# A change to a kernel

A Trainium2 kernel in raw Bass. Each change is traced through the code before it is run; then its result is given, and at the end why.

## The inputs

From the reference program:

~~~python
D_MODEL = 1024
BATCH = 1
SEQ = 512
DEPTH = 2
N_MIXERS = 2
N_A_LAYERS = (DEPTH + 1) // 2
N_B_LAYERS = DEPTH // 2
HG_EXPAND = 128
HG_HEADS = D_MODEL // HG_EXPAND
HG_KDIM = HG_EXPAND
HG_VDIM = D_MODEL // HG_HEADS
HG_CHUNK = 32
ATT_HEAD_DIM = 128
ATT_HEADS = D_MODEL // ATT_HEAD_DIM
DILATED_GROUPS = ((128, 1), (512, 4), (2048, 16))
N_GROUPS = len(DILATED_GROUPS)
ATT_QKV_COLS = N_GROUPS * 3 * ATT_HEADS * ATT_HEAD_DIM
ROPE_THETA = 500000.0
ROPE_DIM = ATT_HEAD_DIM // 4
D_FF = -(-(8 * D_MODEL) // (3 * 256)) * 256
NORM_EPS = 1e-6
ATT_HEADS_2 = 8
ATT_KV_HEADS = 2
ATT_HEAD_DIM_2 = 64
ATT_GROUP = ATT_HEADS_2 // ATT_KV_HEADS
WINDOW = 128
ATT_BLOCK = 128
ROPE_DIM_2 = ATT_HEAD_DIM_2 // 4
M_HEADS = 4
M_QK_DIM = 64
M_V_DIM = 128
M_CHUNK = 64
D_FF_2 = 4 * D_MODEL
EPS = 1e-6
ATT_Q_W = ATT_HEADS_2 * ATT_HEAD_DIM_2
ATT_KV_W = ATT_KV_HEADS * ATT_HEAD_DIM_2
M_QK_W = M_HEADS * M_QK_DIM
M_V_W = M_HEADS * M_V_DIM
D_IN = sum(IN_WIDTHS)
def setup_inputs(seed=0):
    out = dict(first_inputs(seed))
    for name, value in second_inputs(seed + 1).items():
        if name != "x":
            out[name + "_2"] = value
    return out
def setup_inputs(seed=0):
    import zlib
    import numpy as np
    out = dict(_drawn_inputs(seed))
    spreads = {}
    factors = {'norm_mix_2': 6.487,
     'att_q_norm_2': 8.0,
     'att_k_norm_2': 8.0,
     'att_sinks_2': 34.363,
     'm_head_norm_2': 8.0,
     'norm_ffn_2': 3.713}
    for name, (base, spread) in spreads.items():
        noise = np.random.default_rng([zlib.crc32(name.encode()), seed]).standard_normal(out[name].shape)
        drawn = base * np.exp(spread * noise) if base else spread * noise
        out[name] = jnp.asarray(drawn.astype(out[name].dtype))
    for name, factor in factors.items():
        out[name] = (out[name] * factor).astype(out[name].dtype)
    return out
~~~

## The kernel

This version passes the check below. Parts that the changes do not touch are left out, as marked.

~~~python
import concourse.bass as bass
import numpy as np
from concourse import mybir
from contextlib import ExitStack
F32 = mybir.dt.float32
F32R = mybir.dt.float32r
BF16 = mybir.dt.bfloat16
U16 = mybir.dt.uint16
I32 = mybir.dt.int32
ACT = mybir.ActivationFunctionType
ALU = mybir.AluOpType
AX = mybir.AxisListType.X
P = 128
S = 512
D = 1024
KT = D // P
TB = S // P
# ... lines 18 to 20 left out
ATT_HEADS, GROUPS = 8, 3
# ... lines 22 to 33 left out
def constants():
# ... lines 35 to 68 left out
    a_, r_ = np.arange(32), np.arange(4)
    tok = (4 * a_[None, :] + r_[:, None]).reshape(-1)
    qt, qa = tok[:, None], np.tile(a_, 4)[:, None]
    same4 = (qa - a_[None, :]) % 4 == 0
    dil = []
    for i in range(TB):
        keys = np.arange(-P if i else 0, P)[None, :]
        ok1 = np.concatenate([np.ones((P, 32 * i), bool), a_[None, :] <= qa], 1)
        ok2 = ok1 & np.tile(same4, (1, i + 1))
        dil += [n((keys <= qt) & (keys >= qt - P)), n(ok1), n(ok2)]
# ... lines 79 to 88 left out
    at, where = 0, {}
# ... lines 90 to 96 left out
    def take(self, sem, n=1):
        self.seen[sem] = self.seen.get(sem, 0) + n
        self.eng.wait_ge(sem, self.seen[sem])
# ... lines 100 to 103 left out
    def give(self, ins, sem, n=1):
        ins.then_inc(sem, n)
        self.given[sem] = self.given.get(sem, 0) + n
# ... lines 107 to 110 left out
def gemm_plan():
# ... lines 112 to 116 left out
    def ffn1(l):
        for half, n in enumerate(FF1_TILES):
# ... lines 119 to 123 left out
    add("at_v", 6, KT, "act")
# ... lines 125 to 140 left out
        g.update(c0=c, t0=t, inner0=inner, mine=freed[g["evictor"]], other=freed["dve" if g["evictor"] == "act" else "act"])
# ... lines 142 to 146 left out
def build(nc, a, out, where1, where2, where3, stop=None):
# ... lines 148 to 156 left out
    with ctx:
        hT = sb("hT", [P, KT, S])
        yT = sb("yT", [P, KT, S])
        with ExitStack() as room:
            junk, n_tokens = sb("squares_of_x", [P, TB, D], F32, room), sb("x_normed", [P, TB, D], F32, room)
# ... lines 162 to 180 left out
        with ExitStack() as room:
            hg_q, hg_f, hg_g = (sb(n, [P, 8, S], F32, room) for n in ("hg_q", "hg_f", "hg_g"))
            hg_v = sb("hg_v", [P, TB, D], F32, room)
# ... lines 184 to 188 left out
        with ExitStack() as room:
            at_v = sb("at_v", [P, TB, GROUPS * D], F32, room)
            at_qk = sb("at_qk", [P, 2, 2 * GROUPS, S], F32, room)
        with ExitStack() as room:
            gate = sb("gate", [P, 16, S], F32, room)
            with ExitStack() as sub:
# ... lines 195 to 197 left out
                with ExitStack() as sub2:
                    z_q = sb("z_q", [P, 4, S], F32, sub2)
                    z_v = sb("z_v", [P, TB, P], F32, sub2)
# ... lines 201 to 213 left out
        att_p, att_pt = [tmp[:, 0, :], tmp[:, 1, :]], [tmp[:, 2, :], tmp[:, 3, :]]
        att_o, att_rot = [tmp[:, 4, 0:P], tmp[:, 4, P:2 * P]], tmp[0:32, 5:7, :]
        win_p, win_pt = [tmp[:, 4, :], tmp[:, 5, :]], [tmp[:, 6, :], tmp[:, 7, :]]
# ... lines 217 to 221 left out
        X = ctx.enter_context(nc.psum_tensor("X", [P, 4, 512], F32))
# ... lines 223 to 245 left out
        hs = {k: sem("hgrn_" + k) for k in ("logs", "sums", "decays", "ready", "scores", "masked", "k_end", "k_end_transposed", "k_end_copied", "updates",
                                            "states", "output", "squares", "std", "normed", "transposed", "scaled", "done")}
        ms = {k: sem("mlstm_" + k) for k in ("softplus", "rows", "rows_exp", "rows_upper", "rows_split", "columns", "columns_copied", "k_transposed", "k_copied", "exponents", "weights_exp",
                                             "q_alone", "k_end", "scores", "decay", "weights", "q_decayed", "updates", "states",
                                             "output", "squares", "variance", "std", "normed", "transposed", "done")}
        ws = {k: sem("window_" + k) for k in ("q_squares", "k_squares", "q_sums", "k_sums", "q_std", "k_std", "q_scaled", "q_rotated", "k_rotated", "k_ready",
                                              "scores", "maximum", "weights", "normalized", "transposed", "copied", "output", "done", "sinks")}
        s_gate = sem("gates_ready")
        at = {k: sem("attention_" + k) for k in ("rotated", "scores", "maximum", "weights", "transposed", "copied",
                                                 "output", "scaled", "output_transposed", "done")}
# ... lines 256 to 258 left out
        mk = lambda k, lo, hi: masks[:, where3[k][0] + lo:where3[k][0] + hi].bitcast(BF16)
        identb = mk("identb", 0, P)
        rhs_a, rows_b = tmp[:, 0, 0:P], tmp[:, 0, P:2 * P]
        flat = lambda t: t.rearrange("p a s -> p (a s)")
        x_view = flat(yT[:, :, :]).rearrange("p (b n) -> p b n", b=TB)
        Xf = flat(X[:, :, :])
        u_full = flat(n_tokens[:, :, :]).rearrange("p (k s) -> p k s", k=KT)
        out_view = X[:, 2:4, :].rearrange("p b (i c) -> p (b i) c", c=256)
        banks, banksf = (X, G), (Xf, flat(G[:, :, :]))
        LBC, HNG, MHN = 104, 112, 120
        NMIX, NFFN, QN, KN = 64, 80, 96, 98
        A1, C1, A2, C2 = 0, 8, 16, 24
        blk = lambda j: slice(j * P, (j + 1) * P)
        PASSES = ((0, 0), (0, 1), (1, 0))
        SUM_COLS = 96
        sums_of = lambda bank: bank[:, 0:TB * SUM_COLS].rearrange("p (j c) -> p j c", c=SUM_COLS)
        z_run = lambda *parts: [(sum(n for _, n in parts[:i]), first, n) for i, (first, n) in enumerate(parts)]
        Z_COLUMNS = (z_run((Z["q_a"], 512)), z_run((Z["k_a"], P), (Z["o_m"], P), (Z["q_m"], 256)), z_run((Z["k_m"], 512)),
                     z_run((Z["v_m"] + 256, 256), (Z["v_a"], P), (Z["if"], 2 * M_HEADS)), z_run((Z["o_m"] + P, 3 * P)))
        ATT_TILES, ATT_TICKS = ATT_HEADS * TB, 24
        def att_width(i):
            return (256 if i else P), 32 * (i + 1)
        def att_mask(i):
            lo = sum(sum(att_width(j)) + 32 * (j + 1) for j in range(i))
            return lo, lo + att_width(i)[0] + 64 * (i + 1)
        def att_start(t):
# ... lines 285 to 291 stand in the diff
        Z_TICKS, ZG_TICK, BR_TICK = 80, 40, 72
        WIN_UNITS = 2 * SW_HEADS
        def z_tick(T):
            if T < ZG_TICK:
                return "z", T // 8, T % 8 // 4, T % 4
            if T < BR_TICK:
                return "zg", (T - ZG_TICK) // 8, T % 8 // 4, T % 4
            return "br", (T - BR_TICK) // 4, 0, T % 4
        def z_ended(T):
            if not 8 <= T - 1 < Z_TICKS:
                return None
            kind, b, s, m = z_tick(T - 1)
            return (kind, b, m) if kind == "br" or s == 1 else None
        M_SPLIT = {BR_TICK + 3: (4, 5), BR_TICK + 7: (6,), Z_TICKS + 4: (7,)}
        def win_start(u):
            return 26 + 2 * u
        def win_at(T, after):
            return [u for u in range(WIN_UNITS) if win_start(u) + after == T]
        def head_start(h):
            return 62 + 4 * h
        def heads_at(T, after):
            return [h for h in range(M_HEADS) if head_start(h) + after == T]
        def keys_of(i):
            return (i - 1, i) if i else (0,)
        def m_bank(c):
            return (2, c // 2) if c % 2 else (c // 6, c // 2 % 3)
# ... lines 318 to 340 left out
        TAILS = {"hg_out": "ffn_in00", "ffn_out01": "at_v", "at_out": "ffn_in10", "ffn_out11": "z0",
                 "mo0": "ff_in00", "ff_out01": "z1", "mo1": "ff_in10"}
        HEADS = set(TAILS.values())
        half = [slice(0, 256), slice(256, 512)]
# ... lines 345 to 350 left out
        def summed_tile(name, b, m):
            if name in HEADS and b == 0 and name != "at_v":
# ... lines 353 to 385 left out
        def source(name, s, b, k0, k1):
            rows = lambda w: w.rearrange("(t p) n -> p t n", p=P)[:, k0:k1, :]
            one = lambda w, n=512, off=0: [(0, rows(w)[:, :, bass.ds(b * 512 + off, n)])]
            if name == "hg":
                kind, hf = HG[b]
                return [(0, rows(a["hgrn_w_in"][0])[:, :, bass.ds(D * "qfvg".index(kind) + 512 * hf, 512)])]
# ... lines 392 to 395 left out
            if name == "at_v":
                return [(0, rows(a["attn_w_in"][0])[:, :, (b // 2) * 3 * D + 2 * D + (b % 2) * 512:][:, :, 0:512])]
# ... lines 398 to 425 left out
        def _(sp):
# ... lines 427 to 441 left out
            for p, b in enumerate(FIRST_ADA):
# ... lines 443 to 455 left out
            for name in order:
                g = plan[name]
                if name == "at_v":
# ... lines 459 to 496 left out
        def _(act):
# ... lines 498 to 530 left out
            def norm_tail(name):
# ... lines 532 to 550 left out
                def deviation(hf, bank):
                    n.take(s_sqd)
                    j = slice(2 * hf, 2 * hf + 2)
                    n.give(sc.activation(rstd[:, 0, j], sums_of(X[:, bank, :])[:, j, 0], ACT.Sqrt, bias=EPS, scale=1.0 / D), s_std)
# ... lines 555 to 557 left out
                def sum_squares(hf, i):
# ... lines 559 to 562 left out
                    k = slice(4 + 2 * i, 6 + 2 * i)
# ... lines 564 to 571 left out
                def y_scale(k, cols):
                    n.give(sc.activation(yT[:, k, cols], yT[:, k, cols], ACT.Identity, scale=mix[:, c0 + 8 + k:c0 + 9 + k]), s_yout)
                def new_h_squares(hf, i):
# ... lines 575 to 578 left out
                    k = slice(4 + 2 * i, 6 + 2 * i)
# ... lines 580 to 620 left out
                else:
                    n.own(s_first)
                    sum_squares(0, 0)
                    y_scale(0, slice(0, 512))
                    y_scale(1, slice(0, 512))
                    sum_squares(0, 1)
                    y_scale(2, slice(0, 512))
                    deviation(0, 0)
                    y_scale(3, slice(0, 512))
# ... lines 630 to 676 left out
            n.give(sc.activation(rstd[:, 0, :], stat[:, 0:TB], ACT.Sqrt, bias=EPS, scale=1.0 / D), st["std"])
# ... lines 678 to 703 left out
            def hgrn(T):
                Dc, Di = (lambda h: hg_g[:, h % 4, :]), (lambda h: hg_g[:, 4 + h % 4, :])
                for hf in range(2):
                    four = slice(4 * hf, 4 * hf + 4)
# ... lines 708 to 730 left out
                for h in hg_at(T, 3):
                    n.take(hs["output"])
# ... lines 733 to 753 left out
                    hgrn(T)
                    if T < HG_TICKS and T % 4 == 2:
                        split("hg", T // 8, T % 8 // 4)
                    if T == 61:
                        act.wait_ge(s_inner, plan["hg"]["inner0"] + plan["hg"]["blocks"])
                        hg_upper(range(4))
                act.wait_ge(s_tile, plan["hg_out"]["t0"])
                hg_upper(range(4, KT))
            def hg_upper(ks):
                for k in ks:
                    n.take(hs["done"])
                    n.give(sc.copy(u_hi[:, k, :], hg_g[:, k, :]), s_uhi)
            def attention(T):
                for t in att_at(T, 2):
                    i, w0 = t % TB, att_width(t % TB)[0]
                    act.wait_ge(at["transposed"], t + 1)
                    nb, pt = w0 // P, att_pt[t % 2]
                    if i < TB - 1:
                        sc.copy(pt[:, 0:w0], X[:, 2, 0:w0])
                        ins = sc.copy(pt[0:32 * (i + 1), w0:w0 + 256], X[0:32 * (i + 1), 2, w0:w0 + 256])
                    else:
                        ins = sc.copy(pt, X[:, 2, :])
                    ins.then_inc(at["copied"], 1)
                for t in att_at(T, 1):
                    w = sum(att_width(t % TB)) + 32 * (t % TB + 1)
                    act.wait_ge(at["maximum"], t + 1)
# ... lines 780 to 786 stand in the diff
                        sc.copy(yT[:, h, :].rearrange("p (i a r) -> p i a r", i=TB, r=4), X[:, 3, :].rearrange("p (i r a) -> p i a r", i=TB, r=4)).then_inc(at["done"], 1)
                        n.made(at["done"], 1)
            def attention_tick(T):
                attention(T)
                p, tau = divmod(T - 1, ATT_TICKS)
                b, s, m = tau // 8, tau % 8 // 4, tau % 4
                if 0 <= p < 4 and s == 1:
                    g = plan[f"at_qk{p}"]
                    par, place = att_place(b, m)
                    if p:
                        act.wait_ge(at["scores"], 8 * p - 4 + 4 * par)
                    evicted(g, b, m, lambda: sc.copy(at_qk[:, par, place, :], G[:, m, :]))
                p, tau = divmod(T, ATT_TICKS)
                b, s, m = tau // 8, tau % 8 // 4, tau % 4
                if p < 4 and m == 2:
                    split(f"at_qk{p}", b, s)
                ks = {93: range(0, 4), 100: range(4, 6), 107: range(6, 7), att_last: range(7, 8)}.get(T, ())
                if T == 93:
                    act.wait_ge(s_inner, plan["at_qk3"]["inner0"] + plan["at_qk3"]["blocks"])
                elif T == 100:
                    act.wait_ge(s_tile, plan["at_out"]["t0"])
                for k in ks:
                    act.wait_ge(at["done"], k + 1)
                    n.own(at["done"])
                    n.give(sc.copy(u_hi[:, k, :], yT[:, k, :]), s_uhi)
            def window_keys(T, l):
# ... lines 813 to 815 left out
                elif T in (12, 13):
                    i = 2 * (T - 12)
                    n.take(ws["q_sums"])
                    n.give(sc.activation(tmp[:, i:i + 2, :], X[:, i:i + 2, :], ACT.Sqrt, bias=EPS, scale=1.0 / SW_DIM), ws["q_std"])
                elif T == 14:
                    act.wait_ge(s_free["act"], plan[f"z{l}"]["mine"] + 5)
                    n.give(sc.activation(tmp[:, 4, :], z_k[:, 0, :], ACT.Square), ws["k_squares"])
                elif T == 16:
                    n.take(ws["k_sums"])
                    n.give(sc.activation(tmp[:, 4, :], X[:, 0, :], ACT.Sqrt, bias=EPS, scale=1.0 / SW_DIM), ws["k_std"])
                elif T == 24:
                    n.take(ws["k_rotated"])
                    n.take(ws["q_scaled"])
                    for kv in range(2):
                        for a_ in range(2):
                            ins = sc.copy(tmp[64 * a_:64 * a_ + 64, kv, :], z_k[64 * kv:64 * kv + 64, 0, :])
                    n.give(ins, ws["k_ready"])
            def window(T, l):
                for u in win_at(T, 4):
                    n.take(ws["transposed"])
                    w = 2 * P * len(keys_of(u % 4))
                    n.give(sc.copy(win_pt[u % 2][:, 0:w], X[:, 2, 0:w]), ws["copied"])
                for u in win_at(T, 1):
                    c = 12 * (u % 2)
                    n.take(ws["maximum"])
                    for a_ in range(2):
# ... lines 842 to 848 stand in the diff
            def m_gates(T):
                if T == 41:
                    act.wait_ge(s_free["act"], z_freed[0])
                    n.give(sc.activation(row[0], z_if[:, 1, :], ACT.Abs), s_act)
                    n.own(s_act)
                    n.give(sc.activation(row[0], row[0], ACT.Exp, scale=-1.0), s_act)
                    n.own(s_act)
                    n.give(sc.activation(row[0], row[0], ACT.Ln, bias=1.0), ms["softplus"])
                elif T == 51:
                    n.take(ms["rows"])
                    sc.copy(cosT[32:32 + M_HEADS, :], z_if[:, 0, :])
                    sc.activation(cosT[64:64 + M_HEADS, :], row[1], ACT.Exp)
                    sc.activation(cosT[96:96 + M_HEADS, :], row[3], ACT.Exp, scale=-1.0)
                    sc.activation(row[0], row[0], ACT.Exp)
                    n.give(sc.activation(srow[:, 6, :], srow[:, 5, :], ACT.Exp), ms["rows_exp"])
                elif T == 53:
                    sc.copy(sel_r[:, :], sel4[0:M_HEADS, :])
                    n.give(sc.copy(max_hi[:, :], row[2]), ms["rows_upper"])
                elif T == 58:
                    n.own(ms["rows_exp"])
                    n.give(sc.copy(decay_hi[:, :], row[0]), ms["rows_upper"])
            z_freed = [0]
            def gate_sigmoids(T, l):
                if T == 64:
                    act.wait_ge(s_free["act"], plan[f"zg{l}"]["mine"] + 8)
                    n.give(sc.activation(z_om[:, :, :], z_om[:, :, :], ACT.Sigmoid), s_gate)
# ... lines 875 to 881 left out
            def mlstm(T):
                for pr in range(2):
                    if T == 61 + pr:
                        n.take(ms["k_transposed"])
                        n.give(sc.copy(tmp[:, (4, 6)[pr], :], X[:, 1 + pr, :]), ms["k_copied"])
# ... lines 887 to 891 left out
                for h in heads_at(T, 5):
                    n.take(ms["output"])
# ... lines 894 to 898 left out
            def z_ticks(l):
                z_freed[0] = plan[f"z{l}"]["mine"] + 20
                for T in range(8, Z_TICKS):
# ... lines 902 to 906 left out
                    if T == BR_TICK - 3:
                        act.wait_ge(s_inner, plan[f"zg{l}"]["inner0"] + plan[f"zg{l}"]["blocks"])
                        act.wait_ge(ws["done"], n.given[ws["done"]])
# ... lines 910 to 922 left out
            def m_split(T):
                for k in M_SPLIT.get(T, ()):
                    n.take(ms["done"])
                    n.give(sc.copy(u_hi[:, k, :], yT[:, k, :]), s_uhi)
            def z_evict(l, kind, b, m):
# ... lines 928 to 939 left out
                elif b == 3:
                    evicted(g, b, m, lambda: sc.copy(z_vm[:, m, 2:4, 0:P], G[:, m, 0:256].rearrange("p (h d) -> p h d", h=2)),
                            lambda: sc.copy(z_v[:, m, :], G[:, m, 256:256 + P]),
# ... lines 943 to 949 left out
            for name in order:
# ... lines 951 to 967 left out
                elif name == "at_v":
                    linear(name, lambda g, b: [evicted(g, b, m, lambda: sc.copy(at_v[:, m, b * 512:b * 512 + 512], G[:, m, :])) for m in range(4)])
# ... lines 970 to 974 left out
                elif name.startswith("at_qk"):
                    p = int(name[-1])
                    for T in range(ATT_TICKS * p, ATT_TICKS * (p + 1) if p < 3 else att_last + 1):
# ... lines 978 to 1010 left out
        def _(dve):
# ... lines 1012 to 1093 left out
            def boundary(name):
# ... lines 1095 to 1119 left out
                def reciprocal(hf):
                    n.take(s_std)
                    j = slice(2 * hf, 2 * hf + 2)
                    n.give(v.reciprocal(rstd[:, 1, j], rstd[:, 0, j]), s_rstd)
                def scaled(hf, i):
# ... lines 1125 to 1130 left out
                    k = slice(4 * i, 4 * i + 4)
                    n.give(tt(yT[:, k, half[hf]], yT[:, k, half[hf]], wide(hf, 4), ALU.mult), s_dve)
                def added(hf, k0, k1):
                    n.own(s_dve)
                    k = slice(k0, k1)
                    n.give(tt(hT[:, k, half[hf]], hT[:, k, half[hf]], yT[:, k, half[hf]], ALU.add), s_h)
                def y_summed(hf, i):
                    k = slice(4 + 2 * i, 6 + 2 * i)
# ... lines 1139 to 1147 left out
                def added_sum(hf, i):
                    k = slice(4 + 2 * i, 6 + 2 * i)
# ... lines 1150 to 1364 left out
            def hg_gated(h):
                n.take(hs["scaled"])
                dve.wait_ge(s_free["act"], hg_landed("g", h))
                n.give(tt(hg_g[:, h, :], hg_q[:, h, :], hg_g[:, h, :], ALU.mult), hs["done"])
# ... lines 1369 to 1371 left out
            def hg_ticks():
                for T in range(HG_TICKS):
# ... lines 1374 to 1377 left out
                    elif T == 62:
                        n.own(hs["done"])
# ... lines 1380 to 1389 left out
                n.own(hs["done"])
# ... lines 1391 to 1393 left out
                n.own(hs["done"])
                hg_lower(7)
            def rope_tables():
                n.take(s_con, 48)
                two_pi = 2 * np.pi
                c_a = float(np.float32(6.28125))
                c_b = float((np.array([two_pi - c_a], np.float32).view(np.uint32) & np.uint32(0xFFFFF000)).view(np.float32)[0])
                c_c = float(np.float32(two_pi - c_a - c_b))
                magic = float(1.5 * 2 ** 23)
                link(v.tensor_copy(tmp[:, 0, :], sinT[:, :].bitcast(I32)))
                link(ts(tmp[:, 0, :], tmp[:, 0, :], freq, None, ALU.mult))
                link(ts(tmp[:, 1, :], tmp[:, 0, :], float(1 / two_pi), magic, ALU.mult, ALU.add))
                link(ts(tmp[:, 1, :], tmp[:, 1, :], -magic, None, ALU.add))
                for c in (c_a, c_b, c_c):
                    link(stt(tmp[:, 0, :], tmp[:, 1, :], -c, tmp[:, 0, :], ALU.mult, ALU.add))
                n.give(ts(tmp[:, 2, :], tmp[:, 0, :], 3.1415925, -3.1415925, ALU.min, ALU.max), d2a)
                n.take(a2d)
                link(ts(sinT[:, :], sinT[:, :], sign, None, ALU.mult))
                n.take(a2d)
            def rope(x, rot, mask, parts, tiles):
                wide = lambda t: t[0:parts, :].unsqueeze(1).broadcast_to([parts, tiles, S])
                link(v.stream_shuffle(rot, x, mask))
                tt(rot, rot, wide(sinT), ALU.mult)
                link(tt(x, x, wide(cosT), ALU.mult))
                return tt(x, x, rot, ALU.add)
            def attention(T):
                for t in att_at(T, 0):
                    w = sum(att_width(t % TB)) + 32 * (t % TB + 1)
                    c = 4 * (t % 2)
# ... lines 1423 to 1429 stand in the diff
                    ts(att_o[t % 2], X[:, t % 2, 0:P], stat[:, c + 3:c + 4], None, ALU.mult).then_inc(at["scaled"], 1)
            def rotation(p, b, j, part):
                swap = [(i + 16) % 32 for i in range(32)]
                par, place = att_place(b, 2 * j)
                x = at_qk[0:32, par, place:place + 2, :]
                wide = lambda t: t[0:32, :].unsqueeze(1).broadcast_to([32, 2, S])
                if part == 0:
                    dve.wait_ge(s_free["act"], plan[f"at_qk{p}"]["mine"] + 4 * b + 2 * j + 2)
                    if n.given.get(at["rotated"]):
                        n.own(at["rotated"])
                    link(v.stream_shuffle(att_rot, x, swap))
                    tt(att_rot, att_rot, wide(sinT), ALU.mult)
                else:
                    link(tt(x, x, wide(cosT), ALU.mult))
                    n.give(tt(x, x, att_rot, ALU.add), at["rotated"])
            def attention_tick(T):
                attention(T)
                for j in range(2):
                    for part in range(2):
                        p, tau = divmod(T - 7 - 2 * j - part, ATT_TICKS)
                        if 0 <= p < 4 and tau % 8 == 0:
                            rotation(p, tau // 8, j, part)
                            if (p, tau // 8, j, part) == (3, 2, 1, 1):
                                v.sem_inc(s_rope1, 1)
                p, tau = divmod(T, ATT_TICKS)
                if p < 4 and tau % 4 == 3:
                    split(f"at_qk{p}", tau // 8, tau % 8 // 4)
                ks = {93: range(0, 4), 100: range(4, 6), 107: range(6, 7), att_last: range(7, 8)}.get(T, ())
# ... lines 1458 to 1487 left out
            def window(T, l):
                for u in win_at(T, 2):
# ... lines 1490 to 1494 left out
                for u in win_at(T, 0):
# ... lines 1496 to 1550 left out
            def k_end(h):
                pr = h // 2
                for j in range(TB):
                    ins = ts(tmp[:, 3, blk(j)], z_km[:, j, pr * P:(pr + 1) * P], mcol[:, 16 + 4 * j + h:17 + 4 * j + h], None, ALU.mult)
                n.give(ins, ms["k_end"])
            def mlstm(T, l):
# ... lines 1557 to 1595 left out
                for h in heads_at(T, 7):
# ... lines 1597 to 1599 left out
                    n.give(stt(yT[:, 4 + h, :], X[:, 3, :], cols_a[:, MHN + 4 * l + h:MHN + 4 * l + h + 1], z_om[:, h, :],
                               ALU.mult, ALU.mult), ms["done"])
# ... lines 1602 to 1623 left out
            def m_split(T):
                for k in M_SPLIT.get(T, ()):
                    n.own(ms["done"])
# ... lines 1627 to 1641 left out
            for name in order:
# ... lines 1643 to 1673 left out
                elif name == "at_v":
                    linear(name, nothing)
                    rope_tables()
                elif name.startswith("at_qk"):
                    p = int(name[-1])
                    for T in range(ATT_TICKS * p, ATT_TICKS * (p + 1) if p < 3 else att_last + 1):
# ... lines 1680 to 1719 left out
        def _(pe):
            n = Counts(pe)
            mm, tr = nc.tensor.matmul, nc.tensor.transpose
# ... lines 1723 to 1741 left out
            def plain(name, b, x_hi, x_lo, tiles, x0, chunks, ms=range(4), tick=None):
                g = plan[name]
                for s in chunks:
# ... lines 1745 to 1748 left out
                    for m in ms:
# ... lines 1750 to 1765 left out
                        for part in (spec if isinstance(spec, list) else [None]):
                            for k in range(nk):
# ... lines 1768 to 1771 left out
                                for iw, ix in PASSES:
                                    first = kk == 0 and (iw, ix) == (0, 0) and (part is None or part is spec[0])
                                    last = kk == last_k and (iw, ix) == (1, 0)
                                    if part is None:
                                        c0, c1_ = spec or (m * P, m * P + P)
                                        ins = mm(G[0:c1_ - c0, m, :], w[iw][:, k, c0:c1_], xs[ix][:, x0(b) + kk, :],
                                                 start=first, stop=last, skip_group_check=True)
                                    else:
                                        tok, (c0, c1_), (o0, o1) = part
                                        ins = mm(G[:, m, o0:o1], tokens(xs[ix][:, kk, :], tok), w[iw][:, k, c0:c1_],
                                                 start=first, stop=last, skip_group_check=True)
# ... lines 1783 to 1786 left out
            def last_k_apart(name, b, x_hi, x_lo, x0, tick):
# ... lines 1788 to 1791 left out
                def step(m, k):
                    if m == 0:
                        pe.wait_ge(split_done, base + x0(b) + k + 1)
                    for iw, ix in PASSES:
                        ins = mm(G[:, m, :], w[iw][:, k, blk(m)], xs[ix][:, x0(b) + k, :], start=(k, iw, ix) == (0, 0, 0), stop=(k, iw, ix) == (3, 1, 0),
                                 skip_group_check=True)
# ... lines 1798 to 1807 left out
            def half_step(name, hf, s, m, k, b, x_hi, x_lo):
                g, slot, kk = plan[name], slot_of(name, b, s), 4 * s + k
                w, xs = (w_hi[slot], w_lo[slot]), (x_hi, x_lo)
                for iw, ix in PASSES:
                    ins = mm(half_tile(hf, m), w[iw][:, k, m * P:m * P + P], xs[ix][:, kk, half[hf]],
                             start=m % 2 == 0 and kk == 0 and (iw, ix) == (0, 0), stop=kk == g["ktiles"] - 1 and (iw, ix) == (1, 0),
                             skip_group_check=True)
# ... lines 1815 to 1871 left out
            def column_sums(bank, sq, js, start):
                for j in js:
                    ins = mm(X[:, bank, SUM_COLS * j:SUM_COLS * j + SUM_COLS], sq[:, blk(j)], ones[:, 0:SUM_COLS], start=start and j == 0, stop=True,
                             skip_group_check=True)
# ... lines 1876 to 1901 left out
            def spread(hf):
                n.take(s_rstd)
                for j in range(2 * hf, 2 * hf + 2):
                    ins = mm(X[:, 1 + 2 * hf, blk(j)], rstd[:, 1, j:j + 1].broadcast_to([P, P]), ident, start=True, stop=True, skip_group_check=True)
                n.give(ins, s_spread)
            def head(name, x_hi, x_lo, tiles):
# ... lines 1908 to 1912 left out
                for hf in range(2):
# ... lines 1914 to 1916 left out
                    for s in range(2):
# ... lines 1918 to 1927 left out
                        for k, ms in steps:
                            kk = 4 * s + k
                            pe.wait_ge(s_u, base + 8 * hf + kk + 1)
                            for m in ms:
                                if by_token:
                                    for iw, ix in PASSES:
                                        ins = mm(G[:, m, :], xs[ix][:, kk, blk(m)], w[iw][:, k, :], start=kk == 0 and (iw, ix) == (0, 0),
                                                 stop=kk == 7 and (iw, ix) == (1, 0), skip_group_check=True)
# ... lines 1936 to 1941 left out
                            done = ms[-1] == tiles_of[-1]
                            if hf and kk == 3 and done:
# ... lines 1944 to 1951 left out
                            elif kind == "d":
# ... lines 1953 to 1957 left out
                                elif kk == 5 and done:
                                    second_h_sums()
                                elif kk == 6 and not done:
# ... lines 1961 to 1963 left out
                            elif kk == 5 and done:
                                second_h_sums()
                            elif kk == 6 and not done:
                                spread(1)
            before = {b: plan[a_]["mine"] + 8 for a_, b in TAILS.items()}
            kind_before = {b: "s" if residual(a_) is None else "f" if a_.startswith("ffn_out") else "d" for a_, b in TAILS.items()}
            def ada_sum(i):
# ... lines 1971 to 1973 left out
                for q in range(4):
                    ins = mm(X[:, 3, SUM_COLS * q:SUM_COLS * q + SUM_COLS], accs[:, i % 2, blk(q)], ones[:, 0:SUM_COLS], start=True, stop=True,
                             skip_group_check=True)
# ... lines 1977 to 1985 left out
            def first_direct(p):
                pe.wait_ge(s_ada_first[p][0], 16)
                for q in range(4):
                    for k in range(ON_PE[p]):
                        mm(X[:, FIRST_SUMS[p], q:q + 1], first_raw[p][:, 0, k, blk(q)], cond[:, k:k + 1], start=q == k == 0, stop=False, skip_group_check=True)
            def first_sum(p):
                pe.wait_ge(s_astep, 8 * p + 8)
                for q in range(4):
                    ins = mm(X[:, FIRST_SUMS[p], q:q + 1], first_acc(p)[:, blk(q)], ones[:, 0:1], start=p not in ON_PE and q == 0, stop=True, skip_group_check=True)
                ins.then_inc(s_asum, 1)
            def first_block(x_hi, x_lo):
                def step(s, m, k):
                    w, xs = (w_hi[s], w_lo[s]), (x_hi, x_lo)
                    for iw, ix in PASSES:
                        ins = mm(G[:, m, :], w[iw][:, k, blk(m)], xs[ix][:, 4 * s + k, :], start=(s, k, iw, ix) == (0, 0, 0, 0),
                                 stop=(s, k, iw, ix) == (1, 3, 1, 0), skip_group_check=True)
# ... lines 2002 to 2051 left out
            def hgrn(T):
# ... lines 2053 to 2055 left out
                for h in hg_at(T, 0):
                    n.take(hs["ready"])
                    for j in range(TB):
                        ins = mm(X[:, 2, blk(j)], hg_f[:, h, blk(j)], hg_q[:, h, blk(j)], start=True, stop=True, skip_group_check=True)
# ... lines 2060 to 2063 left out
                for h in hg_at(T, 1):
                    n.take(hs["k_end_copied"])
                    n.take(hs["masked"])
                    if h:
                        pe.wait_ge(hs["normed"], h)
                    back = sum(hg_back(e) < T for e in range(HG_HEADS))
                    if back:
                        pe.wait_ge(hs["scaled"], back)
                    if h % 4 == 0:
                        pe.wait_ge(s_free["act"], hg_landed("v", h + 3))
                    for c in range(15):
                        r = slice(32 * (c % 4), 32 * (c % 4) + 32)
                        ins = mm(X[:, c % 4, blk(c // 4)], tmp[r, 1, blk(c // 4)], hg_v[r, c // 4, blk(h)],
                                 start=True, stop=True, skip_group_check=True)
                    n.give(ins, hs["updates"])
                for h in hg_at(T, 3):
                    n.take(hs["states"])
                    for j in range(TB):
                        mm(X[:, 0, blk(j)], tmp[:, 2 + h % 2, blk(j)], hg_v[:, j, blk(h)], start=j == 0, stop=False, skip_group_check=True)
                    for c in range(1, 16):
                        r = slice(32 * (c % 4), 32 * (c % 4) + 32)
                        ins = mm(X[r, 0, blk(c // 4)], hg_q[:, h, 32 * c:32 * c + 32], hg_state[:, c, :],
                                 start=False, stop=c == 15, skip_group_check=True, tile_position=(0, 32 * (c % 4)))
                    n.give(ins, hs["output"])
                for h in [h for h in range(HG_HEADS) if hg_back(h) == T]:
                    n.take(hs["normed"])
                    transposes(X[:, 1, :], lambda j: tmp[:, 5, blk(j)], TB, hs["transposed"])
# ... lines 2091 to 2097 stand in the diff
                        pe.wait_ge(at["done"], h)
                    ins = tr(X[:, 3, blk(i)], att_o[t % 2], ident)
                    if i == TB - 1:
                        ins.then_inc(at["output_transposed"], 1)
                for t in att_at(T, 0):
                    h, i = divmod(t, TB)
                    w0, w1 = att_width(i)
                    lo, hi = att_mask(i)
                    if i == 0:
                        pe.wait_ge(at["rotated"], 3 * h + 3)
                    if t >= 2:
                        pe.wait_ge(at["scaled"], t - 1)
                    q, k = (lambda g: at_qk[:, h % 2, 2 * g, :]), (lambda g: at_qk[:, h % 2, 2 * g + 1, :])
                    Sx = X[:, t % 2, :]
                    mm(Sx[:, 0:hi - lo], identb, mk("dil", lo, hi), start=True, stop=False, skip_group_check=True)
                    for g in range(GROUPS):
                        c0, c1_ = (w0 + w1 * (g - 1), w0 + w1 * g) if g else (0, w0)
                        for r in range(4):
                            keys = k(g)[:, r:P * i + P:4] if g else k(0)[:, P * i + P - w0:P * i + P]
# ... lines 2117 to 2122 stand in the diff
                    nb = w0 // P
                    pe.wait_ge(at["weights"], t + 1)
                    if t:
                        pe.wait_ge(at["copied"], t)
                    for j in range(nb):
                        tr(X[:, 2, blk(j)], att_p[t % 2][:, blk(j)], ident)
                    for g in (1, 2):
# ... lines 2130 to 2148 stand in the diff
                    if T in OUT_TICKS:
                        if T == OUT_TICKS[0]:
                            pe.wait_ge(s_free["act"], plan["at_out"]["other"])
                        plain("at_out", 0, u_hi, u_lo, None, lambda b: 0, range(1), ms=(OUT_TICKS.index(T),))
            def window_keys(T):
                if T in (11, 12):
                    if T == 11:
                        n.take(ws["q_squares"])
                    for t in range(2 * (T - 11), 2 * (T - 11) + 2):
                        ins = mm(X[:, t, :], halves, tmp[:, t, :], start=True, stop=True)
                    n.give(ins, ws["q_sums"])
                elif T == 15:
                    n.take(ws["k_squares"])
# ... lines 2162 to 2179 stand in the diff
                    if u == 0:
                        n.take(ws["k_ready"])
                        n.take(ws["q_rotated"], 2)
                    else:
                        n.take(ws["weights"])
                    for a_ in range(2):
                        mm(X[:, a_, 0:256], identb, mk("sw", 256 if i else 0, 512 if i else 256), start=True, stop=False, skip_group_check=True)
                    for a_ in range(2):
                        r = slice(64 * a_, 64 * a_ + 64)
# ... lines 2189 to 2197 stand in the diff
            def gate_columns(T):
                if T != 59:
                    return
                n.take(ms["rows_exp"])
                n.take(ws["weights"])
                for j in range(TB):
                    mm(X[:, 0, 68 * j:68 * j + 68], cosT[:, blk(j)], ident[:, 32:100], start=j == 0, stop=True, skip_group_check=True)
                for h in range(M_HEADS):
                    ins = mm(X[:, 0, 272 + 8 * h:280 + 8 * h], sel4[0:4, blk(h)], srow[:, 6, :], start=False, stop=True, skip_group_check=True)
                n.give(ins, ms["columns"])
# ... lines 2208 to 2213 stand in the diff
                    transposes(X[:, 3, :], lambda j: yT[:, 4 + h, blk(j)], TB, ms["transposed"])
                for h in heads_at(T, 4):
                    n.take(ms["states"])
                    n.take(ms["done"] if h else ws["done"])
                    W, qs = tmp[:, (0, 5)[h % 2], :], tmp[:, (2, 7)[h % 2], :]
                    for j in range(TB):
                        mm(out_view[:, j, 0:P + 1], W[:, blk(j)], z_vm[:, j, h, :], start=j % 2 == 0, stop=False, skip_group_check=True)
                    for c in range(1, 8):
                        r = slice(64 * (c % 2), 64 * (c % 2) + 64)
                        ins = mm(out_view[r, c // 2, 0:P + 1], qs[:, 64 * c:64 * c + 64], m_state[:, c - 1, :],
                                 start=False, stop=c == 7, skip_group_check=True)
                    n.give(ins, ms["output"])
                for h in heads_at(T, 0):
                    pr, sel = h // 2, sel_r[:, blk(h)]
                    if h == 0:
                        n.take(ms["columns_copied"])
                        n.take(ms["k_copied"])
                    mm(X[:, 0, :], identb, mk("ml", 0, 512), start=True, stop=False)
                    if h == 0:
                        n.take(ms["rows_split"])
                    mm(X[:, 0, :], sel, max_hi[:, :], start=False, stop=False)
                    n.give(mm(X[:, 0, :], sel, max_lo[:, :], start=False, stop=True), ms["exponents"])
                    n.take(ms["q_alone"])
                    for j in range(TB):
                        ins = mm(X[:, 1, blk(j)], tmp[:, (4, 6)[pr], blk(j)], tmp[:, 1, blk(j)], start=True, stop=True, skip_group_check=True)
                    n.give(ins, ms["scores"])
                for h in heads_at(T, 1):
# ... lines 2241 to 2243 left out
                    mm(X[:, 0, :], sel_r[:, blk(h)], decay_hi[:, :], start=True, stop=False)
                    n.give(mm(X[:, 0, :], sel_r[:, blk(h)], decay_lo[:, :], start=False, stop=True), ms["decay"])
                for h in heads_at(T, 2):
# ... lines 2247 to 2251 left out
                    for c in range(7):
                        r = slice(64 * (c % 2), 64 * (c % 2) + 64)
                        bank, i = m_bank(c)
                        ins = mm(X[:, bank, (P + 1) * i:(P + 1) * (i + 1)], tmp[r, 3, blk(c // 2)], z_vm[r, c // 2, h, :],
                                 start=True, stop=True, skip_group_check=True)
# ... lines 2257 to 2270 left out
            def value_tiles(b, m):
                return [(m if b < 2 else slice(m, S, 4), (0, 512), (0, 512))]
# ... lines 2273 to 2293 left out
            for name in order:
# ... lines 2295 to 2311 left out
                elif name == "at_v":
# ... lines 2313 to 2326 left out
                elif name.startswith("br"):
                    u_ready()
                    linear(name, u_hi, u_lo, x0=lambda b: 0 if b < 2 else 4, tick=lambda t: z_steps(BR_TICK + t) if t <= 8 else None)
                    n.take(ms["done"])
# ... lines 2331 to 2348 left out
def make(nc, inputs, stop=None):
# ... lines 2350 to 2354 left out
    arrays.update(in_con1=con1, in_con2=con2, in_masks=masks)
# ... lines 2356 to 2358 left out
    out = nc.dram_tensor("out", (1, S, D), F32, kind="ExternalOutput").ap()
# ... lines 2360 to 2368 left out
~~~

## The check

Each version is built for the chip and then run in the instruction-level simulator with its race detector on. The run must end, and the outputs must be finite and agree with the reference within bounds. A version can fail by a data race, a semaphore race, a deadlock, NaN or inf, wrong values, a read of memory that it has not written, or a refusal by the build. The simulator fills memory that was never written with NaN and refuses most reads of bytes that still belong to an earlier tile.

## Change 1, to the kernel above

~~~diff
--- before.py
+++ after.py
@@ -285,7 +285,7 @@
             return 18 + 12 * (t // TB) + 3 * (t % TB)
         def att_at(T, after):
             return [t for t in range(ATT_TILES) if att_start(t) + after == T]
-        att_last = att_start(ATT_TILES - 1) + 8
+        att_last = att_start(ATT_TILES - 1) + 7
         def att_place(b, m):
             tile_ = 4 * b + m
             return tile_ // 6, tile_ % 6
@@ -780,7 +780,7 @@
                     c = 4 * (t % 2)
                     sc.activation(att_p[t % 2][:, 0:w], X[:, t % 2, 0:w], ACT.Exp, bias=stat[:, c + 1:c + 2], scale=ATT_SCALE,
                                   accum_out=stat[:, c + 2:c + 3]).then_inc(at["weights"], 1)
-                for t in att_at(T, 7):
+                for t in att_at(T, 6):
                     if t % TB == TB - 1:
                         h = t // TB
                         act.wait_ge(at["output_transposed"], h + 1)
@@ -842,7 +842,7 @@
                         sc.activation(win_p[u % 2][:, 256 * a_:256 * a_ + 256], X[:, a_, 0:256], ACT.Exp,
                                       bias=stat[:, c + 2 + a_:c + 3 + a_], scale=SW_DIM ** -0.5, accum_out=stat[:, c + 4 + a_:c + 5 + a_])
                     n.give(sc.activation(stat[:, c + 6:c + 8], stat[:, c + 6:c + 8], ACT.Exp), ws["weights"])
-                for u in win_at(T, 6):
+                for u in win_at(T, 7):
                     if u % 4 == 3:
                         n.take(ws["output"])
                         n.give(sc.copy(yT[:, u // 4, :], X[:, 3, :]), ws["done"])
@@ -1423,7 +1423,7 @@
                     dve.wait_ge(at["scores"], t + 1)
                     link(v.tensor_reduce(stat[:, c:c + 1], X[:, t % 2, 0:w], AX, ALU.max))
                     ts(stat[:, c + 1:c + 2], stat[:, c:c + 1], -ATT_SCALE, None, ALU.mult).then_inc(at["maximum"], 1)
-                for t in att_at(T, 5):
+                for t in att_at(T, 4):
                     c = 4 * (t % 2)
                     dve.wait_ge(at["output"], t + 1)
                     link(v.reciprocal(stat[:, c + 3:c + 4], stat[:, c + 2:c + 3]))
@@ -2091,7 +2091,7 @@
             def hg_tiles(b, m):
                 return [(m, (0, 512), (0, 512))] if HG[b][0] == "v" else None
             def attention(T):
-                for t in att_at(T, 6):
+                for t in att_at(T, 5):
                     h, i = divmod(t, TB)
                     pe.wait_ge(at["scaled"], t + 1)
                     if i == 0 and h:
@@ -2117,6 +2117,19 @@
                             ins = mm(Sx[32 * r:32 * r + 32, c0:c1_], q(g)[:, P * i + r:P * i + P:4], keys,
                                      start=False, stop=True, skip_group_check=True, tile_position=(0, 32 * r))
                     ins.then_inc(at["scores"], 1)
+                for t in att_at(T, 3):
+                    h, i = divmod(t, TB)
+                    w0, w1 = att_width(i)
+                    nb, pt, o = w0 // P, att_pt[t % 2], X[:, t % 2, 0:P]
+                    cols = lambda g: slice(g * D + h * P, g * D + (h + 1) * P)
+                    pe.wait_ge(at["copied"], t + 1)
+                    for g in (1, 2):
+                        for r in range(4):
+                            mm(X[32 * r:32 * r + 32, t % 2, 0:P], pt[0:w1, P * (nb + g - 1) + 32 * r:P * (nb + g - 1) + 32 * r + 32],
+                               at_v[0:w1, r, cols(g)], start=g == 1, stop=False, skip_group_check=True, tile_position=(0, 32 * r))
+                    for j in range(nb):
+                        ins = mm(o, pt[:, blk(j)], at_v[:, i - nb + 1 + j, cols(0)], start=False, stop=j == nb - 1, skip_group_check=True)
+                    ins.then_inc(at["output"], 1)
                 for t in att_at(T, 2):
                     i = t % TB
                     w0, w1 = att_width(i)
@@ -2130,19 +2143,6 @@
                         c = w0 + w1 * (g - 1)
                         ins = tr(X[0:w1, 2, blk(nb + g - 1)], att_p[t % 2][:, c:c + w1], ident)
                     ins.then_inc(at["transposed"], 1)
-                for t in att_at(T, 4):
-                    h, i = divmod(t, TB)
-                    w0, w1 = att_width(i)
-                    nb, pt, o = w0 // P, att_pt[t % 2], X[:, t % 2, 0:P]
-                    cols = lambda g: slice(g * D + h * P, g * D + (h + 1) * P)
-                    pe.wait_ge(at["copied"], t + 1)
-                    for j in range(nb):
-                        mm(o, pt[:, blk(j)], at_v[:, i - nb + 1 + j, cols(0)], start=j == 0, stop=False, skip_group_check=True)
-                    for g in (1, 2):
-                        for r in range(4):
-                            ins = mm(X[32 * r:32 * r + 32, t % 2, 0:P], pt[0:w1, P * (nb + g - 1) + 32 * r:P * (nb + g - 1) + 32 * r + 32],
-                                     at_v[0:w1, r, cols(g)], start=False, stop=g == 2, skip_group_check=True, tile_position=(0, 32 * r))
-                    ins.then_inc(at["output"], 1)
             def attention_tail():
                 for T in range(4 * ATT_TICKS, att_last):
                     attention(T)
@@ -2162,18 +2162,6 @@
                     n.take(ws["q_std"], 2)
                     n.give(mm(X[:, 0, :], halves, tmp[:, 4, :], start=True, stop=True), ws["k_sums"])
             def window(T):
-                for u in win_at(T, 5):
-                    t, i = divmod(u, 4)
-                    kv, keys = t // 2, keys_of(i)
-                    n.take(ws["copied"])
-                    if i == 0 and u:
-                        n.take(ws["done"])
-                    for j, kb in enumerate(keys):
-                        for a_ in range(2):
-                            ins = mm(X[64 * a_:64 * a_ + 64, 3, blk(i)], z_v[:, kb, 64 * kv:64 * kv + 64], win_pt[u % 2][:, blk(a_ * len(keys) + j)],
-                                     start=i == 0, stop=kb == i, skip_group_check=True, tile_position=(0, 64 * a_))
-                    if i == 3:
-                        n.give(ins, ws["output"])
                 for u in win_at(T, 0):
                     t, i = divmod(u, 4)
                     kv, lo = t // 2, (i - 1) * P if i else 0
@@ -2189,9 +2177,22 @@
                         ins = mm(X[:, a_, 0 if i else P:256], z_q[r, t, blk(i)], tmp[r, kv, lo:(i + 1) * P],
                                  start=False, stop=True, skip_group_check=True)
                     n.give(ins, ws["scores"])
+                for u in win_at(T, 6):
+                    t, i = divmod(u, 4)
+                    kv, keys = t // 2, keys_of(i)
+                    if i == 0 and u:
+                        n.take(ws["done"])
+                    for j, kb in enumerate(keys):
+                        for a_ in range(2):
+                            ins = mm(X[64 * a_:64 * a_ + 64, 3, blk(i)], z_v[:, kb, 64 * kv:64 * kv + 64], win_pt[u % 2][:, blk(a_ * len(keys) + j)],
+                                     start=i == 0, stop=kb == i, skip_group_check=True, tile_position=(0, 64 * a_))
+                    if i == 3:
+                        n.give(ins, ws["output"])
                 for u in win_at(T, 3):
                     cur = (0, 1) if u % 4 else (1,)
                     n.take(ws["normalized"])
+                    if u:
+                        n.take(ws["copied"])
                     for j, c in enumerate([2 * a_ + k for a_ in range(2) for k in cur]):
                         ins = tr(X[:, 2, blk(j)], win_p[u % 2][:, blk(c)], ident)
                     n.give(ins, ws["transposed"])
@@ -2208,6 +2209,8 @@
             def mlstm(T):
                 for pr in range(2):
                     if T == 60 + pr:
+                        if pr:
+                            n.take(ws["copied"])
                         transposes(X[:, 1 + pr, :], lambda j: z_km[:, j, pr * P:(pr + 1) * P], TB, ms["k_transposed"])
                 for h in heads_at(T, 6):
                     n.take(ms["normed"])
~~~

### Trace

1. The hunks, in order.
- `att_last` shrinks by one, from 399 to 398 (`att_start(31)` = 18 + 84 + 9 = 111 for h = 7, i = 3, so really from 119 to 118).
- ACT attention: the copy of X bank 3 into `yT[:, h]` moves from offset 7 to 6; `output_transposed`, `done`.
- ACT window: the copy of bank 3 into `yT[:, u // 4]` moves from offset 6 to 7; `ws["output"]`, `ws["done"]`.
- DVE attention: the scaling of bank `t % 2` into `att_o` moves from 5 to 4; `output`, `scaled`.
- PE attention: the output transpose into bank 3 moves from 6 to 5.
- PE attention: the value matmuls move from offset 4 to 3, stand before the offset-2 block, and change order and `start`.
- PE window: the value matmuls move from 5 to 6, after the score block, and lose `n.take(ws["copied"])`.
- PE window offset 3 gains `n.take(ws["copied"])` for u > 0.
- PE `mlstm` gains one `n.take(ws["copied"])` at T = 61.

2. Attention accumulation flags. The four g = 1 matmuls carry `start=True`, each on partitions `32 * r:32 * r + 32` of bank `t % 2`. Does one clear another's sum? The Trainium skill, PSUM — Partial Sum Buffer, states that a first matmul clears the written bits of its bank only on the quadrants it writes. The four quadrants are disjoint and together cover 128 partitions at columns 0:128. The g = 2 matmuls and the full-width `mm(o, ...)` with `start=False` therefore add. The sum is the same as before, and `at["output"]` rides on the last matmul. All operands start at partition 0, so they share a row position.

3. Attention schedule, s = `att_start(t)`, spacing 3. Per tick the PE order is 5, 0, 3, 2; ACT 2, 1, 6; DVE 0, 4.
- Tile t: scores PE s, maximum DVE s, Exp ACT s+1, transpose PE s+2, copy ACT s+2, values PE s+3, scale DVE s+4, transpose PE s+5, `yT` copy ACT s+6.
- PE tick s+3: scores of t+1 wait `scaled >= t`, that is scale(t−1), in DVE tick s+1, which needs output(t−1) from PE tick s. Met.
- values(t) waits `copied >= t + 1`, given in ACT tick s+2 after `transposed` of PE tick s+2. Met.
- DVE tick s+4 has scale(t) alone, needing PE tick s+3. PE tick s+5 waits `scaled >= t + 1` from it.
- t = 4 (h = 1, start 30): the transpose at tick 35 waits `done >= 1`; ACT gives it at tick 27 + 6 = 33, after `output_transposed` from PE tick 32.
No wait points forward in any stream, so no cycle forms here.

4. Attention buffers. values(t) overwrites bank `t % 2`, last read by Exp(t); the chain `weights`, transposed, `copied >= t + 1` orders it. Does copy(t+2) overwrite `att_pt` under values(t)? It waits on transposed(t+2), issued behind `weights(t+2)`, `maximum`, `scores(t+2)`, and those waited `scaled >= t + 1`, which follows output(t). `stat[:, c+2]` and `att_o[t % 2]` are reused by t+2: Exp(t+2) follows scale(t) by the same chain; scale(t+2) waits output(t+2), incremented at PE tick s+9, after the transpose of t at s+5. The last tile: PE tick 116 lies in `range(96, 118)`, ACT tick 117 precedes `att_last` = 118, where `done >= 8` is awaited. Head 6 finishes at 99 + 6 = 105, before 107.

5. Window counts, s = 26 + 2u, u = 0..15 (four `yT` tiles of four units). `copied` is given 16 times, at ACT tick s+4. Takes: 15 at offset 3, one at T = 61. At transpose(u) PE waits `copied >= u`, so copy(u−1) has left bank 2. ACT tick for copy(u−1) is s+2, before PE tick s+3.

6. Does values(u) still follow copy(u)? values(u) runs at tick s+6; transpose(u+1) at s+5 has waited `copied >= u + 1`. For u = 0: tick 31 waits 1, values at 32. For u = 7: tick 45 waits 8, values at 46. For u = 14: tick 59 waits 15, values at 60. For u = 15 there is no transpose(16); the take in `mlstm` at T = 61 raises the wait to 16, and values(15) runs at tick 62. copy(15) is at ACT tick 60 and needs transpose(15) from PE tick 59. That wait also guards the transposes into bank 2 at T = 61. Every read is covered.

7. The overwrite of `win_pt[u % 2]`. copy(u+2) at ACT tick s+8 waits `transposed` for u+2, from PE tick s+7, which stands after values(u) at tick s+6. The Trainium skill, TensorE: Matmul & The Clock Gate, states that matmuls start and end in program order and that a transpose is a matmul. The increment therefore covers values(u).

8. Bank 3 and `ws["done"]`. values(3) is at tick 38 and gives `output`; ACT copies at 32 + 7 = 39; values(4) at tick 40 takes `done` = 1. The same holds at 47/48 and 55/56. Within tick 40, scores(7) comes first and waits on Exp(6) from ACT tick 39, which needs scores(6) at PE tick 38. No cycle.

9. The tail of the window meets the start of `mlstm`. values(15) now runs at tick 62 (before: 61) and reads `win_pt[1]` = `tmp[:, 7, :]` and `z_v`. At ACT T = 61, pr = 0: `sc.copy(tmp[:, 4, :], X[:, 1, :])`, which is `win_p[0]`, unchanged. At ACT T = 62, pr = 1: the copy writes `tmp[:, 6, :]` = `win_pt[0]`, last read by values(14) at PE tick 60. It waits on `k_transposed` = 2 from PE tick 61, after values(14). Ordered. `tmp[:, 7]` is written again as `qs` for odd h; head 1 starts at 66, and any such write hangs on PE results of tick 62 or later, such as `decay` at tick 67. Those DVE lines are left out.

10. Does the later final `done` block anything? ACT gives the fourth at tick 63, needing `output` from PE tick 62. PE takes it at `head_start(0) + 4` = 66, before writing `out_view`, banks 2:4. Between: at T = 64, `m_bank(c)` gives bank 2 for odd c, and `c // 6` = 0 or 1 for even c, so bank 3 is untouched. At T = 62 PE waits `k_copied` and `columns_copied`, and `q_alone`; the first comes from ACT tick 61, needing PE tick 60. If `mlstm(62)` precedes `window(62)`, its waits do not depend on `ws["done"]` in the printed lines. ACT's `wait_ge(ws["done"], ...)` at T = 69 follows tick 63.

11. Weighing. Step 1's first figure was corrected in place to 118. No printed line yields a race, a cycle or a wrong sum. The riskiest new access is values(15) reading `tmp[:, 7, :]` at tick 62 without a wait of its own; `if pr: n.take(ws["copied"])` at T = 61 closes it. The reuse of `tmp` by the unprinted DVE `mlstm` lines remains the open risk. The version is expected to pass.

Verdict before the run: it passes the check (chance of passing: 77 in 100).

### Result

The version passed the check. It also gave the right result on a Trainium2 chip.

## Why change 1 passed

A near version failed with a data race:

~~~text
PsumBankConflict: PSUM bank conflict (core 0): PE WRITE(X) and the earlier Activation READ(X) both use PSUM bank 6, partitions 0-31, and nothing orders them: the earlier instruction is Activation instruction #791 and engine PE is only synchronized with Activation instructions through #787.
Prior Instruction I-2466 : ACT TensorCopy wait:S[window_transposed]>=1 out=[dt.float32@tmp_set+3072:[[4096, 128], [1, 256]]] in=[dt.float32@X_set+1024:[[2048, 128], [1, 256]]]  update:S[window_copied]++1
[cut]
~~~

From that version to this one:

~~~diff
--- before.py
+++ after.py
@@ -2181,5 +2181,4 @@
                     t, i = divmod(u, 4)
                     kv, keys = t // 2, keys_of(i)
-                    n.take(ws["copied"])
                     if i == 0 and u:
                         n.take(ws["done"])
@@ -2193,4 +2192,6 @@
                     cur = (0, 1) if u % 4 else (1,)
                     n.take(ws["normalized"])
+                    if u:
+                        n.take(ws["copied"])
                     for j, c in enumerate([2 * a_ + k for a_ in range(2) for k in cur]):
                         ins = tr(X[:, 2, blk(j)], win_p[u % 2][:, blk(c)], ident)
@@ -2209,4 +2210,6 @@
                 for pr in range(2):
                     if T == 60 + pr:
+                        if pr:
+                            n.take(ws["copied"])
                         transposes(X[:, 1 + pr, :], lambda j: z_km[:, j, pr * P:(pr + 1) * P], TB, ms["k_transposed"])
                 for h in heads_at(T, 6):
~~~

The tightest place is X bank 2 in the PE `window`. ACT reads it in `sc.copy(win_pt[u % 2][:, 0:w], X[:, 2, 0:w])` at offset 4, and the next unit's transposes overwrite it one tick later. In the earlier passing kernel the value block at offset 5 stood first in the tick, and its `n.take(ws["copied"])` protected those transposes. With the values at offset 6, the near version reaches transpose(1) at tick 31 but its first take only at tick 32.

The message shows this: a PE write into X against the ACT copy I-2466, which waits `window_transposed>=1` and reads `X_set+1024`, that is `X[:, 2]`, for unit 0. The PE instruction is cut; it is likely transpose(1).

Here `if u: n.take(ws["copied"])` makes transpose(u) wait for u copies, and `if pr: n.take(ws["copied"])` at T = 61 waits for the sixteenth before the `z_km` transposes into bank 2. These 15 + 1 takes also order values(u) after copy(u). A version lacking only the T = 61 take: not run.

The rule comes from the message and from the Trainium skill, PSUM — Partial Sum Buffer: two engines on one bank and quadrant need a semaphore between them, or, when they access it at the same time, the chip raises a collision and reads can return wrong data.

The trace in hindsight. The forecast was right. Steps 5 and 6 decided it: `copied >= u` before transpose(u), and the sixteenth take at T = 61.

Step 1 is false in "from 399 to 398"; `att_start(31)` is 111, so `att_last` goes from 119 to 118, as the same line then says. Step 4's "`maximum`, `scores(t+2)`, and those waited `scaled >= t + 1`" and the tick counts of steps 3 to 10 recount correctly.

Step 9 rested on left-out DVE lines for the later write of `tmp[:, 7]`, step 10 on the left-out order of `mlstm` and `window` within a tick, and step 5 inferred 16 units. The pass settles these for this run.

To carry over. When a block holding a counted wait moves later in a hand-scheduled engine stream, list every instruction that stood behind that wait, not only the block's own reads. Check that each rewrite of a shared PSUM bank still follows the other engine's read, for the first unit and the last.
